# A change to a kernel

A Trainium2 kernel in raw Bass. Each change is traced through the code before it is run; then its result is given, and at the end why.

## The inputs

From the reference program:

~~~python
D_MODEL = 1024
BATCH = 1
SEQ = 512
DEPTH = 2
N_META = 16
GRID_W = 64
Q_BLOCK = 128
HEAD_DIM = 64
A_HEADS = D_MODEL // 256
A_VDIM = 2 * HEAD_DIM
B_HEADS = D_MODEL // 128
B_KV_HEADS = 2
C_HEADS = D_MODEL // 64
C_KV_HEADS = 2
WINDOW = 128
D_FF = 4 * D_MODEL
REL_BUCKETS = 32
REL_MAX_DIST = 128
REL_HEADS = A_HEADS + C_HEADS
ROPE_THETA = 10000.0
ROPE_AXIS_DIM = HEAD_DIM // 2
EPS = 1e-6
NEG_INF = -1e30
N_EVEN = (DEPTH + 1) // 2
N_ODD = DEPTH // 2
A_Q = A_HEADS * 2 * HEAD_DIM
A_K = A_HEADS * 2 * HEAD_DIM
A_V = A_HEADS * A_VDIM
B_Q = B_HEADS * HEAD_DIM
B_K = B_KV_HEADS * HEAD_DIM
B_V = B_KV_HEADS * HEAD_DIM
EVEN_SPLITS = (A_Q, A_Q + A_K, A_Q + A_K + A_V, A_Q + A_K + A_V + B_Q, A_Q + A_K + A_V + B_Q + B_K)
EVEN_IN = A_Q + A_K + A_V + B_Q + B_K + B_V
EVEN_MIX = A_HEADS * A_VDIM + B_HEADS * HEAD_DIM
C_Q = C_HEADS * HEAD_DIM
C_K = C_KV_HEADS * HEAD_DIM
ODD_SPLITS = (C_Q, C_Q + C_K)
ODD_IN = C_Q + 2 * C_K
ODD_MIX = C_HEADS * HEAD_DIM
def setup_inputs(seed=0):
    out = dict(first_inputs(seed))
    for name, value in second_inputs(seed + 1).items():
        if name != "x":
            out[name + "_2"] = value
    return out
def setup_inputs(seed=0):
    import zlib
    import numpy as np
    out = dict(_drawn_inputs(seed))
    spreads = {}
    factors = {'qk_norm': 8.0,
     'sinks': 8.0,
     'g_mix_2': 3.339,
     'a_re_2': 200.0,
     'a_im_2': 77.696,
     'log_dt_2': 95.704,
     'b_re_2': 148.32,
     'b_im_2': 155.528,
     'c_re_2': 154.752,
     'c_im_2': 137.104,
     'g_ffn_2': 3.1}
    for name, (base, spread) in spreads.items():
        noise = np.random.default_rng([zlib.crc32(name.encode()), seed]).standard_normal(out[name].shape)
        drawn = base * np.exp(spread * noise) if base else spread * noise
        out[name] = __import__('jax').numpy.asarray(drawn.astype(out[name].dtype))
    for name, factor in factors.items():
        out[name] = (out[name] * factor).astype(out[name].dtype)
    return out
~~~

## The kernel

This version passes the check below. Parts that the changes do not touch are left out, as marked.

~~~python
from contextlib import ExitStack, contextmanager
import math
import numpy as np
import concourse.bass as bass
from concourse import mybir
F32 = mybir.dt.float32
F32R = mybir.dt.float32r
I32 = mybir.dt.int32
ALU = mybir.AluOpType
ACT = mybir.ActivationFunctionType
AX_X = mybir.AxisListType.X
ds = bass.ds
P = 128
D_MODEL = 1024
SEQ = 512
N_META = 16
LEN = SEQ + N_META
HALF = LEN // 2
LEAD = 512 - HALF
DT = D_MODEL // P
# ... lines 21 to 29 left out
BIAS_W = 928
# ... lines 31 to 33 left out
BAND_W = LEAD_2 + 3 * P
FIRST_W = LEAD_2 + 2 * P
# ... lines 36 to 42 left out
SUPER = 8
GROUPS_HEADS = [(g, hd) for g in range(3) for hd in range(4)]
# ... lines 45 to 50 left out
def shape_constants():
# ... lines 52 to 63 left out
    rows = np.concatenate([np.repeat(np.arange(8), 64), np.zeros(N_META)]).astype(np.float32)
    cols = np.concatenate([np.tile(np.arange(64), 8), np.zeros(N_META)]).astype(np.float32)
# ... lines 66 to 80 left out
    def __init__(self, eng, sems, split=False):
        self.split = split
        self.eng, self.sems, self.n, self.i, self.per = eng, sems, {}, None, {}
    def at(self, name, back=0):
        v = self.n.get(name, 0) - back
        assert v > 0, name
        if self.i is None or not self.per.get(name, 0):
            return v
        v = self.i * self.per[name] + v
        if self.split:
            v = self.eng.to_reg(v)
            self.eng.wait_ge(self.sems[name], 1)
        return v
    def due(self, name, back=0):
        return self.n.get(name, 0) > back
    def up(self, name, by=1):
        self.saw(name, by)
        return by
    def saw(self, name, by=1):
        self.n[name] = self.n.get(name, 0) + by
    @contextmanager
    def loop(self, turns, per):
        before = dict(self.n)
# ... lines 104 to 123 left out
    def __init__(self, name, step, steps, body, peel=0, tail=0, order=None, **more):
        self.order = order
        self.name, self.step, self.steps, self.body, self.peel = name, step, steps, body, peel
# ... lines 127 to 132 left out
        self.tiles, self.units = len(step) * body, units.pop()
# ... lines 134 to 136 left out
        at = self.peel * self.body
# ... lines 138 to 152 left out
def transposed_blocks_program(nc, a, out):
# ... lines 154 to 189 left out
    for n, (g, hd) in enumerate(GROUPS_HEADS):
# ... lines 191 to 222 left out
    with ctx:
        def sb(stack, name, shape, dt=F32):
            return stack.enter_context(nc.sbuf_tensor(name, shape, dt))[tuple(slice(None) for _ in shape)]
# ... lines 226 to 229 left out
        ident = sb(ctx, "ident", [P, P])
# ... lines 231 to 237 left out
        stat = sb(ctx, "stat", [P, RING, 8])
# ... lines 239 to 243 left out
        eps, lam_neg, subln, eps_sq = (small[:, n:n + 1] for n in range(4))
# ... lines 245 to 250 left out
        with ExitStack() as s:
            probs_1 = sb(s, "probs_1", [P, RING, 2, LEN])
            probsT_1 = sb(s, "probsT_1", [P, 2, 2, 4, P])
            square_a = sb(s, "square_a", [P, 2, P])
        sb(ctx, "hn_space", [P, 2 * DT * LEN])
        with ExitStack() as s:
            qkv_e = sb(s, "qkv_e", [P, 18, LEN])
            mix_e_hi = sb(s, "mix_e_hi", [P, DT, LEN], F32R)
            mix_e_lo = sb(s, "mix_e_lo", [P, DT, LEN], F32R)
            vtok_e = sb(s, "vtok_e", [P, 5, 5 * P])
            bias_a = sb(s, "bias_a", [P, 4, BIAS_W])
            kx_e = sb(s, "kx_e", [P, 2, LEN])
            zeros = sb(s, "zeros", [P, LEN])
# ... lines 264 to 269 stand in the diff
            rot_e = sb(s, "rot_e", [P, 5, LEN])
            root_e = sb(s, "root_e", [P, 2, LEN])
        with ExitStack() as s:
            sb(s, "pad_x", [P, 34 * LEN])
            xin = sb(s, "xin", [P, 4, D_MODEL])
            meta_in = sb(s, "meta_in", [N_META, D_MODEL])
            rows = sb(s, "rows", [P, P])
# ... lines 277 to 309 left out
        with ExitStack() as s:
            qkv_o = sb(s, "qkv_o", [P, 10, LEN])
            sb(s, "align_o", [P, 96])
            mix_o_hi = sb(s, "mix_o_hi", [P, DT, SEQ], F32R)
            mix_o_lo = sb(s, "mix_o_lo", [P, DT, SEQ], F32R)
# ... lines 315 to 318 left out
            keys_o = sb(s, "keys_o", [P, 2, 2 * BAND_W + 2 * FIRST_W])
# ... lines 320 to 372 left out
        acc = [ctx.enter_context(nc.psum_tensor(f"acc{b}", [P, 2, 512], F32))[:, :, :] for b in range(2)]
        both = ctx.enter_context(nc.psum_tensor("tps", [P, 2, 512], F32))[:, :, :]
        tps = [both[:, b, :] for b in range(2)]
        ops_ = [ctx.enter_context(nc.psum_tensor(f"ops{b}", [P, 512], F32))[:, :] for b in range(2)]
        bias_d = nc.dram_tensor("bias_d", [20, N_REL], F32).ap()
        band_d = nc.dram_tensor("band_d", [20, 512], F32).ap()
        bias_a_d = nc.dram_tensor("bias_a_d", [4, P, BIAS_W], F32).ap()
# ... lines 380 to 385 left out
        sems = {n: ctx.enter_context(nc.semaphore(n)) for n in (
# ... lines 387 to 395 left out
            "hidden_full", "hidden_hi", "hidden_lo",
            "gate", "gated", "mixed_hi", "mixed_lo",
            "negmax", "exp", "recip", "eps_rows", "scaled", "probs", "p_full", "p_stored", "metas",
# ... lines 399 to 405 stand in the diff
            "result", "result_last", "rstd_tok", "out_act", "out_dve", "done")}
        block = ctx.enter_context(nc.Block())
        rstd_tok = stat[:, 0, 0:4]
# ... lines 409 to 412 left out
        flat = [t.rearrange("p f n -> p (f n)") for t in acc]
        flat_t = both.rearrange("p f n -> p (f n)")
        acc1 = [t[:, LEAD:LEAD + LEN] for t in flat]
# ... lines 416 to 430 left out
        def q_cols(t):
            return (P * t, P) if t < 4 else (SEQ, N_META)
        class Pair:
            joint = False
            def turned_metas(self, bank):
                first, n = (1 if self.differ else 0), (1 if self.differ or self.joint else 2)
                at = (1 + first) * self.nq
                rows = 2 * N_META if self.joint else N_META
                return rows, slice(first, first + n), bank[0:rows, at:at + n * self.nq].rearrange(
# ... lines 440 to 449 stand in the diff
                return self.sums[:, o:o + 1] if self.differ else st[:, 2 + o:3 + o]
        def halves(k, own, other, c, n):
            return [(own if o == k else other)[64 * o:64 * o + 64, c:c + n] for o in range(2)]
        def dense_pair(t, q, keys, meta):
            p = Pair()
# ... lines 455 to 499 stand in the diff
            WINDOWS.append((at, lo * P, (hi - lo) * P))
            at += LEAD_2 + (hi - lo) * P
        for i in range(8):
            for t in range(4):
                p = Pair()
                c0, p.nq = q_cols(t)
                lo, hi = max(t - 1, 0), min(t + 2, 4)
# ... lines 507 to 519 stand in the diff
            g = GROUPS_HEADS[n][0]
            return [g == 0 and b > 0 for b in range(4)]
        def wide(b, prev):
            return 2 * P if prev else P
        def bc(t, n):
            return bass.AP(t.tensor, t.offset, [list(x) for x in t.ap] + [[0, n]])
        def start(eng):
            T = Tally(eng, sems, split=eng is nc.scalar or eng is nc.sync)
            T.ring = {"": 0, "t_": 0, "o_": 0}
            T.unit, T.has_tiles = 0, eng is not nc.sync and eng is not nc.gpsimd
# ... lines 530 to 534 left out
        def result(T, kind=""):
# ... lines 536 to 538 left out
        def others(T, kind=""):
# ... lines 540 to 544 left out
        def _(sp):
            T = start(sp)
            def load(dst, src, name):
                sp.dma_start(dst, src).then_inc(sems[name], T.up(name, 16))
# ... lines 549 to 553 left out
            def units(pj, hooks={}, between={}):
                def emit(m0, n):
                    for at in range(n):
                        at = m0 + at
                        m = pj.order[at] if pj.order else at
                        for t, tl in enumerate(pj.step):
                            for w, c0, k0, kt, _, *more in tl:
# ... lines 561 to 563 left out
                                cols = slice(m * P + c0, m * P + c0 + P) if isinstance(m, int) else ds(m * P + c0, P)
# ... lines 565 to 574 left out
            def setup_loads():
# ... lines 576 to 584 left out
                for j in range(CHUNK):
                    with nc.allow_non_contiguous_dma(reason="512 numbers, once"):
                        load(d_chunk[16 * j:16 * j + 16, :], a["d_skip_2"][0].rearrange("g c -> c g"), "lam")
            def swap_heads():
                T.saw("swap_ready", 5)
                sp.wait_ge(sems["swap_ready"], T.at("swap_ready"))
                for q in range(4):
                    r = 32 * q
                    load(rot_e[r:r + 16], qkv_e[r + 16:r + 32, 12:17, :], "rot_in")
                    load(rot_e[r + 16:r + 32], qkv_e[r:r + 16, 12:17, :], "rot_in")
            def bias_a_load():
# ... lines 596 to 601 stand in the diff
                     bass.AP(band_d.tensor, band_d.offset + (4 + hs) * 512 + (P - 1, 2 * P - 1)[n % 2],
                             [[512, 4], [-1, P], [1, w]]), "bands_out")
            def ssm_loads():
                T.saw("vecs")
                sp.wait_ge(sems["vecs"], T.at("vecs"))
                load(rows2[0:16, :], a["a_re_2"][0].rearrange("(j g) p -> j (g p)", g=2), "ssm_par")
                load(rows2[32:48, :], a["a_im_2"][0].rearrange("(j g) p -> j (g p)", g=2), "ssm_par")
                load(ldt[64:80, :], a["log_dt_2"].rearrange("a (j g) -> (a j) g", g=2), "ssm_par")
                for ri, n in enumerate(("re", "im")):
                    load(b_in[:, ri], a[f"b_{n}_2"][0].rearrange("(j g) p c -> (g p) j c", g=2), "ssm_par")
# ... lines 612 to 619 left out
            def bias_c_load(n):
                if n == 0:
                    T.saw("rstd", 3)
                    sp.wait_ge(sems["rstd"], T.at("rstd"))
                    sp.wait_ge(sems["lead_out"], T.at("lead_out"))
                    sp.wait_ge(sems["bands_out"], T.at("bands_out"))
# ... lines 626 to 630 left out
            def rest_of_x():
                load_x(1)
                sp.wait_ge(sems["x_rest"], T.at("x_rest"))
# ... lines 634 to 654 left out
            def ends_load(ri):
                for k in (0, 1):
                    if ri == 0:
                        T.saw(f"ends_out{k}", 4 * 16)
                        sp.wait_ge(sems[f"ends_out{k}"], T.at(f"ends_out{k}"))
# ... lines 660 to 662 left out
            def load_p():
                T.saw("rstd")
                sp.wait_ge(sems["rstd"], T.at("rstd"))
# ... lines 666 to 670 left out
            for q in (1, 3):
                T.saw("out_dve")
                sp.wait_ge(sems["out_dve"], T.at("out_dve"))
                load(out[q * P:(q + 1) * P, :], out_sb[:, q, :], "done")
        @block.gpsimd
        def _(pool):
# ... lines 677 to 682 left out
            def lows(first, end):
                n = first
# ... lines 685 to 687 left out
                turns = (end - n) // 4
                with T.loop(turns, {"hi": 4, "lo": 4}):
                    for s in range(4):
                        low(s, s % 2)
                for n in range(n + 4 * turns, end):
# ... lines 693 to 699 stand in the diff
                        nc.gpsimd.tensor_scalar(a.dest, a.dest, a.squares, None, ALU.mult).then_inc(
                            sems["scaled"], T.up("scaled"))
                    T.saw("recip")
                    pool.wait_ge(sems["recip"], T.at("recip"))
                    st = stat[0:p.nq, s % RING]
                    S = probs_1[0:p.nq, s % RING, 0, 0:p.width]
                    nc.gpsimd.tensor_scalar(S, S, st[:, 4:5], None, ALU.mult).then_inc(
                        sems["scaled"], T.up("scaled"))
            before_even_out = even_in.count + even_last.count + 1
            before_odd_out = sum(x.count for x in order[:order.index(odd_out)]) + 1
            lows(0, before_even_out)
            normalise(B_PAIRS)
            lows(before_even_out, before_odd_out)
            normalise(C_PAIRS)
            lows(before_odd_out, N_UNITS)
        @block.tensor
        def _(pe):
            T = start(pe)
            mm = nc.tensor.matmul
            def open_(kind=""):
                b = take(T, kind)
                if T.due(f"{kind}stored{b}"):
                    pe.wait_ge(sems[f"{kind}stored{b}"], T.at(f"{kind}stored{b}"))
# ... lines 723 to 754 left out
            def unit_ahead(src, parts, wait_for):
                x_hi, x_lo, width = src
# ... lines 757 to 770 left out
            def unit(b, kt, k0, src, first, last, ready=None, again=False, ahead=None, begun=None):
                x_hi, x_lo, width = src
# ... lines 773 to 799 left out
            def project(pj, source=None, ready=None, after_first=None, after={}, after_tile=None, ahead=None, begun=None):
# ... lines 801 to 803 left out
                def emit(m0, n):
                    for m in range(n):
                        for t, tl in enumerate(pj.step):
# ... lines 807 to 812 left out
                            for u, (w, c0, k0, kt, src, *_) in enumerate(tl):
                                last = u == len(tl) - 1
# ... lines 815 to 848 left out
            def attend(pairs, metaT, fill, drain):
# ... lines 850 to 852 left out
                def scores(s):
                    p = pairs[s]
                    if s and pairs[s - 1].differ and not p.differ:
                        T.saw("kswap_in", 5 * 16)
                        pe.wait_ge(sems["kswap_in"], T.at("kswap_in"))
                        T.saw("vmeta_in", 32)
                        pe.wait_ge(sems["vmeta_in"], T.at("vmeta_in"))
                    free = 2 * s if p.wide else 2 * s - 2
                    if s == 0:
                        for kind in ("stored0", "stored1"):
# ... lines 863 to 874 stand in the diff
                        for kind in ("t_stored0", "t_stored1"):
                            pe.wait_ge(sems[kind], T.at(kind))
                    pe.wait_ge(sems["probs"], probs_0 + s + 1)
                    if not p.differ:
                        pe.wait_ge(sems["scaled"], scaled_0 + p.scaled)
# ... lines 880 to 882 left out
                    unit = ident[0:p.nq, 0:p.nq]
                    _, which, to = p.turned_metas(ops_[p.b])
                    if p.joint:
                        both_heads = probs_1[0:p.nq, s % RING].rearrange("p o n -> p (o n)")
                        nc.tensor.transpose(to[:, 0, :], both_heads[:, SEQ:SEQ + 2 * N_META], unit)
                    for o in (1,) if p.differ else (0, 1):
                        S = probs_1[0:p.nq, s % RING, o, :]
                        if not p.joint:
# ... lines 891 to 911 stand in the diff
                        turn(s - LAG)
                    if 0 <= s - LAG - 1 < n:
                        values(s - LAG - 1)
# ... lines 915 to 1004 left out
            def head_sums(n):
                def sums():
# ... lines 1007 to 1041 left out
            pe.wait_ge(sems["kswap_in"], T.at("kswap_in"))
# ... lines 1043 to 1048 left out
            def chunk_ends():
# ... lines 1050 to 1053 left out
                for ri, kind in ((0, "t_"), (1, "o_")):
                    for f in range(2):
                        b = open_(kind)
                        bank = (tps, ops_)[ri][b]
# ... lines 1058 to 1098 left out
                pe.wait_ge(sems["roped"], T.at("roped"))
# ... lines 1100 to 1223 left out
        def _(act):
# ... lines 1225 to 1245 left out
            def project(pj, duty=None, own=(), first=None):
                at_first = [first]
                last = []
# ... lines 1249 to 1275 left out
            def stored(b):
# ... lines 1277 to 1280 left out
            def squares(m, n, second, fresh=None):
# ... lines 1282 to 1329 left out
            def attend(pairs, metaT):
                n, last_square, ring_0 = len(pairs), None, T.ring["o_"]
                stored_0, full_0 = (T.n.get(k, 0) for k in ("s_stored", "p_full"))
                def squares_of(s):
                    a, b = pairs[s], (ring_0 + s) % 2
                    act.wait_ge(sems[f"o_stored{b}"], T.at(f"o_stored{b}", 1))
                    fn(square_a[0:a.nq, s % 2, :], a.dest, ACT.Square, accum_out=a.squares).then_inc(
                        sems["head_sums"], T.up("head_sums"))
                def exponentials(s, o):
                    p = pairs[s]
                    st = stat[0:p.nq, s % RING]
                    S = probs_1[0:p.nq, s % RING, o, 0:p.width]
                    act.wait_ge(sems["s_stored"], stored_0 + 2 * s + o + 1)
                    fn(S, S, ACT.Exp, bias=st[:, o:o + 1], scale=-1.0, accum_out=p.den(st, o)).then_inc(
                        sems["exp"], T.up("exp"))
                def copies(s):
                    p = pairs[s]
                    act.wait_ge(sems["p_full"], full_0 + s + 1)
                    first, k = 1 if p.differ else 0, len(p.tiles[0])
# ... lines 1349 to 1356 stand in the diff
                        src, dst = (x.rearrange("p o k q -> p o (k q)") for x in (src, dst))
                    elif p.differ:
                        src, dst = (x.rearrange("p o k q -> p (o k) q") for x in (src, dst))
                    fn(dst, src, ACT.Copy).then_inc(sems["p_stored"], T.up("p_stored"))
                for s in range(n + LAG):
# ... lines 1362 to 1371 left out
                    if last_square and s == last_square + 2:
                        T.saw("eps_rows")
                        act.wait_ge(sems["eps_rows"], T.at("eps_rows"))
                        fn(dens[:, 3], dens[:, 3], ACT.Sqrt, bias=zeros[:, 0:1], scale=1.0 / 128).then_inc(
# ... lines 1376 to 1378 left out
            def tokens_first(vtok, places):
                for c in places:
                    b = result(T, "t_")
                    act.wait_ge(sems[f"t_full{b}"], T.at(f"t_full{b}"))
                    fn(vtok[:, 0:4, c:c + P], tps[b].rearrange("p (s q) -> p s q", q=P), ACT.Copy).then_inc(
# ... lines 1384 to 1386 left out
                    fn(vtok[0:N_META, 4, c:c + P], tps[b][0:N_META, 0:P], ACT.Copy).then_inc(
# ... lines 1388 to 1407 left out
            fn(small[:, 6:7], eps, ACT.Sqrt).then_inc(sems["metas"], T.up("metas"))
# ... lines 1409 to 1438 left out
            def token_stats():
                for out in (rstd[:, 0:SEQ], rstd[:, SEQ:LEN]):
                    b = result(T, "o_")
                    act.wait_ge(sems[f"o_full{b}"], T.at(f"o_full{b}"))
                    fn(out, ops_[b][:, 0:out.shape[1]], ACT.Copy).then_inc(sems[f"o_stored{b}"], T.up(f"o_stored{b}"))
                T.saw("rstd")
            def even_duty(m, s, t, b):
                if m <= 4:
                    stored(b)
                    fn(sq[:, m % 2, :], qkv_e[:, 12 + m, :], ACT.Square).then_inc(
                        sems["head_square"], T.up("head_square"))
                if 1 <= m <= 5:
                    x = m - 1
                    if x >= 2:
                        T.saw("swap_ready")
                        act.wait_ge(sems["swap_ready"], T.at("swap_ready"))
                    for c, w in ((0, HALF), (HALF, HALF)):
                        o = result(T, "o_")
                        act.wait_ge(sems[f"o_full{o}"], T.at(f"o_full{o}"))
                        fn(root_e[:, x % 2, c:c + w], ops_[o][:, 0:w], ACT.Sqrt, bias=eps,
                           scale=1.0 / 64).then_inc(sems[f"o_stored{o}"], T.up(f"o_stored{o}"))
# ... lines 1460 to 1467 left out
                if m == 2:
                    act.wait_ge(sems["bias_out"], T.at("bias_out"))
                    dma(bias_a_d, bass.AP(bias_d.tensor, bias_d.offset + P - 1, [[N_REL, 4], [-1, P], [1, BIAS_W]]),
# ... lines 1471 to 1477 stand in the diff
                    value_rows()
                if m == 8:
# ... lines 1480 to 1482 left out
                if m == 15:
                    act.wait_ge(sems["bias_out"], T.at("bias_out"))
                    T.saw("roped")
                    act.wait_ge(sems["roped"], T.at("roped"))
# ... lines 1487 to 1501 left out
            def mlp(i, *more):
                for half in range(2):
                    def hidden(m, s, t, b):
# ... lines 1505 to 1508 left out
                        fn(tile((mid_hi, mr_hi)[i], m), x, ACT.Copy).then_inc(
# ... lines 1510 to 1557 left out
                    act.wait_ge(sems["sink_key"], T.at("sink_key"))
                for at, k0, n in WINDOWS[2 * m:2 * m + 2]:
                    fn(keys_o[:, 0, at:at + LEAD_2], k_o[:, SEQ:SEQ + LEAD_2], ACT.Copy).then_inc(
                        sems["keys_packed"], T.up("keys_packed"))
                    fn(keys_o[:, 0, at + LEAD_2:at + LEAD_2 + n], k_o[:, k0:k0 + n], ACT.Copy).then_inc(
                        sems["keys_packed"], T.up("keys_packed"))
            def query_duty(m, s, t, b):
                if m == 0:
                    act.wait_ge(sems["keys_packed"], T.at("keys_packed"))
                    swap_keys(keys_o[:, 1, :], keys_o[:, 0, :])
                    T.saw("cleared", 2)
                    act.wait_ge(sems["cleared"], T.at("cleared"))
                    tokens_first(vtok_o, (0,))
                if m == 6:
                    fn(small[:, 6:7], small[:, 6:7], ACT.Exp, scale=0.0).then_inc(sems["metas"], T.up("metas"))
# ... lines 1573 to 1603 left out
                    act.wait_ge(sems["roped"], T.at("roped"))
# ... lines 1605 to 1611 left out
            def group_exponentials(n):
                g, hd = GROUPS_HEADS[n]
                for b, prev in enumerate(group_keys(n)):
# ... lines 1615 to 1617 left out
                    S = probs_2[:, b, 0:wide(b, prev)]
# ... lines 1619 to 1656 left out
                act.wait_ge(sems["weights"], T.at("weights"))
# ... lines 1658 to 1661 left out
                act.wait_ge(sems["weights"], T.at("weights"))
# ... lines 1663 to 1788 left out
                        fn(small[:, 6:7], eps, ACT.Sqrt).then_inc(sems["metas"], T.up("metas"))
# ... lines 1790 to 1808 left out
        def _(dve):
            T = start(dve)
            v = nc.vector
            def step(ins):
                ins.then_inc(sems["dve"], T.up("dve"))
                dve.wait_ge(sems["dve"], T.at("dve"))
# ... lines 1815 to 1867 left out
                    dve.wait_ge(sems["bias_in"], T.at("bias_in"))
# ... lines 1869 to 1871 left out
            def odd_keys(m, s, t, b):
                dve.wait_ge(sems[f"full{b}"], T.at(f"full{b}"))
                to = qkv_o[:, DT + 1, :] if m else k_o[:, 0:LEN]
# ... lines 1875 to 1896 left out
            def attend(pairs, last_unit):
                n = len(pairs)
                turned_0, full_0 = T.n.get("p_full", 0), [T.n.get(f"s_full{o}", 0) for o in range(2)]
                def tops(s):
# ... lines 1901 to 1903 left out
                    for o in range(2):
                        dve.wait_ge(sems[f"s_full{o}"], full_0[o] + s + 1)
                        bank = flat[o][:, LEAD:] if p.wide else acc[s % 2][:, o, :]
                        v.tensor_tensor_reduce(probs_1[0:p.nq, s % RING, o, 0:p.width], bank[0:p.nq, 0:p.width],
                                               p.bias[o], 1.0, 3e38, ALU.add, ALU.min,
                                               stat[0:p.nq, s % RING, o:o + 1]).then_inc(
                            sems["s_stored"], T.up("s_stored"))
                def shares(s):
# ... lines 1912 to 1915 left out
                    if not p.differ:
                        v.reciprocal(st[:, 4:6], st[:, 2:4]).then_inc(sems["recip"], T.up("recip"))
                        dve.wait_ge(sems["recip"], T.at("recip"))
                        S = probs_1[0:p.nq, s % RING, 1, 0:p.width]
                        v.tensor_scalar(S, S, st[:, 5:6], None, ALU.mult).then_inc(sems["probs"], T.up("probs"))
                        return
                    S = [probs_1[0:p.nq, s % RING, o, 0:p.width] for o in range(2)]
                    step(v.reciprocal(st[:, 5:6], p.den(st, 1)))
                    step(v.scalar_tensor_tensor(st[:, 6:7], st[:, 5:6], lam_neg[0:p.nq], p.den(st, 0), ALU.mult, ALU.mult))
                    v.scalar_tensor_tensor(S[1], S[1], st[:, 6:7], S[0], ALU.mult, ALU.add).then_inc(
                        sems["probs"], T.up("probs"))
                def outputs(s):
# ... lines 1928 to 1941 stand in the diff
                last_output = None
                for s in range(n + LAG + 1):
                    if 0 <= s - LAG - 1 < n:
                        outputs(s - LAG - 1)
                        if pairs[s - LAG - 1].differ and not pairs[s - LAG].differ:
# ... lines 1947 to 1953 left out
                    if last_output and s == last_output + 2:
# ... lines 1955 to 1957 left out
                        v.tensor_tensor(dens[:, 3], dens[:, 3], dens[:, 2], ALU.add).then_inc(
                            sems["eps_rows"], T.up("eps_rows"))
                    if last_output and s == last_output + 4:
                        T.saw("head_norms")
                        dve.wait_ge(sems["head_norms"], T.at("head_norms"))
                        v.reciprocal(dens[:, 3], dens[:, 3]).then_inc(sems["head_norms"], T.up("head_norms"))
# ... lines 1964 to 2213 left out
            for _ in range(2):
                b = others(T, "o_")
                dve.wait_ge(sems[f"o_stored{b}"], T.at(f"o_stored{b}"))
# ... lines 2217 to 2220 left out
            def even_tile(m, s, t, b):
# ... lines 2222 to 2225 left out
                elif x < 8:
                    dve.wait_ge(sems[f"full{b}"], T.at(f"full{b}"))
                    v.tensor_tensor(qkv_e[:, x, 0:N_META], acc1[b][:, SEQ:LEN], rstd[:, SEQ:LEN], ALU.mult).then_inc(
                        sems["dve"], T.up("dve"))
                    store(v.tensor_tensor(qkv_e[:, x, N_META:LEN], real(acc1[b]), real(rstd), ALU.mult), b)
                else:
                    by_rstd(qkv_e)(x, s, t, b)
                if m == 0:
                    gain_products()
                    bias_rows((0, 512))
# ... lines 2236 to 2242 stand in the diff
                    for _ in range(2):
                        o = others(T, "o_")
                        dve.wait_ge(sems[f"o_stored{o}"], T.at(f"o_stored{o}"))
                    step(v.reciprocal(root_e[:, x % 2, :], root_e[:, x % 2, :]))
                    g = gains[:, 64:65] if x < 4 else gains[:, 65:66]
                    q = qkv_e[:, 12 + x, :]
                    v.scalar_tensor_tensor(q, q, g, root_e[:, x % 2, :], ALU.mult, ALU.mult).then_inc(
                        sems["swap_ready"], T.up("swap_ready"))
                if m == 7:
                    lambdas()
                if 9 <= m <= 13:
                    if m == 9:
                        T.saw("rope_in", 16)
                        dve.wait_ge(sems["rope_in"], T.at("rope_in"))
                        T.saw("rot_in", 8 * 16)
                        dve.wait_ge(sems["rot_in"], T.at("rot_in"))
# ... lines 2259 to 2262 left out
                    if m == 13:
                        ins.then_inc(sems["roped"], T.up("roped"))
# ... lines 2265 to 2270 left out
                    step(v.tensor_scalar(lam_neg, lam_neg, -LAM_INIT, None, ALU.add))
                if m == 14:
                    T.saw("bias_out", 32)
# ... lines 2274 to 2281 stand in the diff
            def last_keys():
                T.saw("hi")
                T.saw("lo")
# ... lines 2285 to 2287 left out
                k = qkv_e[:, 7, :]
                c = HALF - N_META
                v.tensor_tensor(k[:, 0:N_META], flat_t[:, 512 + c:512 + HALF], rstd[:, SEQ:LEN], ALU.mult).then_inc(
# ... lines 2291 to 2335 left out
            v.memset(k_o[:, LEN:LEN + 16], 0.0).then_inc(sems["sink_key"], T.up("sink_key"))
            for t in (vtok_o[:, 4, :], metaT_o[:]):
                v.memset(t, 0.0).then_inc(sems["cleared"], T.up("cleared"))
# ... lines 2339 to 2371 left out
            def scan():
                S = state[:, :, :, 1:].rearrange("p r j (c i) -> p r j c i", i=SUPER)
# ... lines 2374 to 2386 left out
                first = [repeat(a_pow[:, ri, :, 0], [2], 1, [SUPER]) for ri in range(2)]
# ... lines 2388 to 2395 left out
                carry = [bc(S[:, ri, :, 0:n, n], n) for ri in range(2)]
# ... lines 2397 to 2444 left out
                dve.wait_ge(sems["rot_in"], T.at("rot_in"))
# ... lines 2446 to 2448 left out
                v.tensor_tensor(x, x, rot_s[:], ALU.subtract).then_inc(sems["roped"], T.up("roped"))
            def group_tops(n):
                g, hd = GROUPS_HEADS[n]
# ... lines 2452 to 2470 left out
            def group_outputs(n):
                g, hd = GROUPS_HEADS[n]
# ... lines 2473 to 2533 left out
                    sems["weights"], T.up("weights"))
# ... lines 2535 to 2544 left out
                    sems["weights"], T.up("weights"))
# ... lines 2546 to 2550 left out
            def combine(part):
                for n in (2 * part, 2 * part + 1):
                    hd, g = n // 3, n % 3
# ... lines 2554 to 2751 left out
~~~

## The check

Each version is built for the chip and then run in the instruction-level simulator with its race detector on. The run must end, and the outputs must be finite and agree with the reference within bounds. A version can fail by a data race, a semaphore race, a deadlock, NaN or inf, wrong values, a read of memory that it has not written, or a refusal by the build. The simulator fills memory that was never written with NaN and refuses most reads of bytes that still belong to an earlier tile.

## Change 1, to the kernel above

~~~diff
--- before.py
+++ after.py
@@ -264,6 +264,8 @@
             dens = sb(s, "dens", [P, 4, 5, 4])
             vm_e = sb(s, "vm_e", [P, 2, P])
             metaT_e = sb(s, "metaT_e", [P, 2, 2, P])
+            q_meta = sb(s, "q_meta", [P, 5 * P])
+            bias_m = sb(s, "bias_m", [P, LEN])
         with ExitStack() as s:
             sb(s, "pad_e", [P, 18 * LEN])
             rope = sb(s, "rope", [P, 2, LEN])
@@ -399,7 +401,7 @@
             "dve", "act",
             "ident_in", "head_norms", "head_sums", "consts", "ends_out0", "ends_out1", "x_in", "x_rest", "meta_in", "vec_in", "vecs", "ssm_par", "ssm_tab", "ssm_out", "ssm_kern",
             "bias_rows", "bias_out", "bias_a_out", "bands_out", "lead_out", "bias_in", "lam", "lam_sum", "tok_root", "diag",
-            "sink_key", "cleared", "rope_in", "swap_ready", "rot_in", "roped", "kswap_in", "keys_packed", "vmeta_in",
+            "sink_key", "cleared", "rope_in", "swap_ready", "rot_in", "roped", "kswap_in", "keys_packed", "vmeta_in", "q_metas",
             "mixer_ready", "h_scaled", "pos_in", "tab_in", "u_ready", "u_out", "u_in", "state_in", "scanned",
             "y_gated", "y_ready", "y_split", "square2", "sumsq2", "attended", "weights", "share_hi", "share_lo", "sel_round", "p_in", "p_split",
             "s_full0", "s_full1", "s_stored", "combined", "group_exp",
@@ -440,10 +442,9 @@
                     "p (o q) -> p o q", o=n)
             def carried(self, bank):
                 at = 4 * P - len(self.carry) * P
-                for tiles in self.carry:
-                    for a, hd, c in tiles:
-                        yield a, bank[:, at:at + a.nq], hd, slice(c, c + a.nq)
-                        at += a.nq
+                for a in self.carry:
+                    yield a, bank[:, at:at + P]
+                    at += P
             differ = False
             carry = ()
             def den(self, st, o):
@@ -455,45 +456,81 @@
             c0, p.nq = q_cols(t)
             p.wide, p.width = True, LEN
             p.q = [q[64 * o:64 * o + 64, c0:c0 + p.nq] for o in range(2)]
-            p.keys = [(c, HALF, keys(c, HALF)) for c in (0, HALF)]
+            p.products = [(o, slice(0, p.nq), c, HALF, p.q[o], keys(c, HALF)[o], True, True)
+                          for c in (0, HALF) for o in range(2)]
             p.meta = meta
             p.tiles = [[x + P * k for k in range(4)] for x in ((0, N_META) if meta else (N_META, N_META))]
             return p
         out_a = qkv_e[:, 8:12, :].rearrange("p a b -> p (a b)")[:, 0:16 * P].rearrange("p (n d) -> p n d", d=P)
         A_PAIRS = []
         for hd in range(4):
-            for t in range(5):
+            for t in range(4):
                 p = dense_pair(t, qkv_e[:, hd, :], lambda c, n, hd=hd: [
                     qkv_e[64 * o:64 * o + 64, 4 + hd, c:c + n] for o in range(2)], 0)
-                c0 = 384 - P * t if t < 4 else 400
+                c0 = 384 - P * t
                 p.differ = True
-                p.sums, p.squares = dens[0:p.nq, 0:2, t, hd], dens[0:p.nq, 3, t, hd:hd + 1]
-                p.bias = [bias_a[0:p.nq, hd, c0:c0 + LEN]] * 2
-                p.v = [[vtok_e[:, k, hd * P:(hd + 1) * P] for k in range(4)] + [vtok_e[:, 4, hd * P:(hd + 1) * P]]]
-                p.dest = out_a[:, 4 * hd + t, :] if t < 4 else qkv_e[0:N_META, 17, hd * P:(hd + 1) * P]
+                p.sums, p.squares = dens[:, 0:2, t, hd], dens[:, 3, t, hd:hd + 1]
+                p.bias = [bias_a[:, hd, c0:c0 + LEN]] * 2
+                p.v = [[vtok_e[:, k, hd * P:(hd + 1) * P] for k in range(5)]]
+                p.dest = out_a[:, 4 * hd + t, :]
+                p.blocks = [(slice(0, P), slice(0, P))]
+                p.mixed = [x[:, hd, P * t:P * t + P] for x in (mix_e_hi, mix_e_lo)]
+                p.part = lambda x: x
                 A_PAIRS.append(p)
+        A_METAS = Pair()
+        A_METAS.wide, A_METAS.width, A_METAS.nq, A_METAS.differ, A_METAS.meta = True, LEN, P, True, 0
+        A_METAS.products = [(o, slice(0, P), c, HALF, q_meta[64 * o:64 * o + 64, hd * P:hd * P + P],
+                             qkv_e[64 * o:64 * o + 64, 4 + hd, c:c + HALF], hd == 0, hd == 3)
+                            for c in (0, HALF) for hd in range(4) for o in range(2)]
+        A_METAS.tiles = [[N_META + P * k for k in range(4)]] * 2
+        A_METAS.sums, A_METAS.squares = dens[:, 0:2, 4, 0], dens[:, 3, 4, 0:1]
+        A_METAS.bias = [bias_m[:]] * 2
+        A_METAS.v = [[vtok_e[:, k, 0:4 * P] for k in range(5)]]
+        A_METAS.dest = qkv_e[:, 17, 0:P]
+        A_METAS.blocks = [(slice(32 * hd, 32 * hd + 32), slice(hd * P, hd * P + P)) for hd in range(4)]
+        A_METAS.mixed = [x[:, 0:4, SEQ:LEN] for x in (mix_e_hi, mix_e_lo)]
+        A_METAS.part = lambda x: x.rearrange("p (h m) -> p h m", m=32)[:, :, 0:N_META]
         B_PAIRS = []
         for i in range(4):
-            for t in range(5):
+            for t in range(4):
                 p = dense_pair(t, qkv_e[:, 12 + i, :], lambda c, n, i=i: [
                     kx_e[0:64, 0, c:c + n] if i // 2 else qkv_e[0:64, 16, c:c + n], kx_e[64:128, 1 - i // 2, c:c + n]], SEQ)
                 p.joint = True
-                p.bias = [zeros[0:p.nq, :]] * 2
+                p.bias = [zeros[:]] * 2
                 vc = 512 + 64 * (i // 2)
                 p.v = [[vtok_e[:, k, vc:vc + 64] for k in range(4)] + [vm_e[:, i // 2, 64 * o:64 * o + 64]]
                        for o in range(2)]
-                c0 = q_cols(t)[0]
-                p.dest = (mix_e_hi[:, 4 + i, c0:c0 + p.nq], mix_e_lo[:, 4 + i, c0:c0 + p.nq])
+                p.sums_of = [(o, slice(64 * o, 64 * o + 64), slice(0, P), slice(0, P)) for o in range(2)]
+                p.part = lambda x: x
+                p.dest = [x[:, 4 + i, P * t:P * t + P] for x in (mix_e_hi, mix_e_lo)]
                 B_PAIRS.append(p)
-        A_TILES = [[(A_PAIRS[5 * hd + t], hd, P * t)] for hd in range(4) for t in range(4)]
-        A_TILES.append([(A_PAIRS[5 * hd + 4], hd, SEQ) for hd in range(4)])
-        for j in range(6, 20):
-            n = 1 if j % 5 < 4 else 3
-            B_PAIRS[j].carry, A_TILES = A_TILES[:n], A_TILES[n:]
-        assert not A_TILES
+        B_METAS = Pair()
+        B_METAS.wide, B_METAS.width, B_METAS.nq, B_METAS.meta = True, LEN, P, SEQ
+        B_METAS.products = []
+        for o in range(2):
+            q = q_meta[:, 4 * P + 64 * o:4 * P + 64 * o + 64]
+            even, odd = (kx_e if o else qkv_e)[0:64, 0 if o else 16, :], kx_e[64:128, 1 - o, :]
+            for c, w in ((0, HALF), (HALF, SEQ - HALF), (SEQ, N_META)):
+                B_METAS.products += [(o, slice(0, 64), c, w, q[0:64], even[:, c:c + w], True, True),
+                                     (o, slice(64, 128), c, w, q[64:128],
+                                      odd[:, (c + N_META) % LEN:(c + N_META) % LEN + w], True, True)]
+        B_METAS.tiles = [[P * k for k in range(4)]] * 2
+        B_METAS.bias = [zeros[:]] * 2
+        B_METAS.v = [[vtok_e[:, k, 512 + 64 * o:576 + 64 * o] for k in range(5)] for o in range(2)]
+        B_METAS.sums_of = [(o, slice(64 * x, 64 * x + 64), slice(64 * x, 64 * x + 32), slice(64 * o, 64 * o + 32))
+                           for o in range(2) for x in range(2)]
+        B_METAS.part = lambda x: x.rearrange("p (v c) -> p v c", v=2)[:, :, 0:32].rearrange(
+            "p v (j m) -> p v j m", j=2)
+        B_METAS.dest = [x[:, 4:8, SEQ:LEN].rearrange("p (v j) m -> p v j m", j=2) for x in (mix_e_hi, mix_e_lo)]
+        waiting = A_PAIRS[:15] + [A_METAS, A_PAIRS[15]]
+        A_PAIRS.insert(12, A_METAS)
+        B_PAIRS.insert(12, B_METAS)
+        for j, n in zip(range(6, 17), (1, 2, 2, 2, 2, 2, 1, 2, 1, 1, 1)):
+            B_PAIRS[j].carry, waiting = waiting[:n], waiting[n:]
+        assert not waiting
         scaled = 0
         for p in A_PAIRS + B_PAIRS:
-            p.scaled = scaled = scaled + (0 if p.differ else 1) + sum(len(tiles) for tiles in p.carry)
+            p.scaled = scaled = scaled + (0 if p.differ else 1) + len(p.carry)
         C_PAIRS, WINDOWS, at = [], [], 0
         for t in range(4):
             lo, hi = max(t - 1, 0), min(t + 2, 4)
@@ -507,13 +544,16 @@
                 n = (hi - lo) * P
                 p.wide, p.width = False, LEAD_2 + n
                 p.q = [qkv_o[64 * o:64 * o + 64, i, c0:c0 + p.nq] for o in range(2)]
-                p.keys = [(0, p.width, halves(i // 4, keys_o[:, 0, :], keys_o[:, 1, :], WINDOWS[t][0], p.width))]
+                keys = halves(i // 4, keys_o[:, 0, :], keys_o[:, 1, :], WINDOWS[t][0], p.width)
+                p.products = [(o, slice(0, P), 0, p.width, p.q[o], keys[o], True, True) for o in range(2)]
                 b0 = BAND_W if t == 0 else 0
                 p.bias = [bias_c[:, 2 * i + o, b0:b0 + p.width] for o in range(2)]
                 p.meta, p.tiles = 0, [[LEAD_2 + P * k for k in range(hi - lo)]] * 2
                 vc = 64 * (i // 4)
                 p.v = [[vtok_o[:, k, vc:vc + 64] for k in range(lo, hi)] + [vtok_o[:, 4, vc:vc + 64]]] * 2
-                p.dest = (mix_o_hi[:, i, c0:c0 + P], mix_o_lo[:, i, c0:c0 + P])
+                p.sums_of = [(o, slice(64 * o, 64 * o + 64), slice(0, P), slice(0, P)) for o in range(2)]
+                p.part = lambda x: x
+                p.dest = [x[:, i, c0:c0 + P] for x in (mix_o_hi, mix_o_lo)]
                 p.scaled = len(C_PAIRS) + 1
                 C_PAIRS.append(p)
         def group_keys(n):
@@ -596,6 +636,10 @@
                 T.saw("bias_a_out", 16)
                 sp.wait_ge(sems["bias_a_out"], T.at("bias_a_out"))
                 load(bias_a[:], bias_a_d.rearrange("h p c -> p h c"), "bias_in")
+                T.saw("cleared", 4)
+                sp.wait_ge(sems["cleared"], T.at("cleared"))
+                for hd in range(4):
+                    load(bias_m[32 * hd:32 * hd + N_META, :], bias_a_d[hd, 0:N_META, 400:400 + LEN], "bias_in")
             def spread_bands(n):
                 hs, at, w = 4 * (n // 2), (0, 3 * P)[n % 2], (3 * P, 2 * P)[n % 2]
                 load(bands_d[hs:hs + 4, :, at:at + w],
@@ -693,7 +737,7 @@
                     low(n % 4, n % 2)
             def normalise(pairs):
                 for s, p in enumerate(pairs):
-                    for a, _, hd, _ in p.carried(ops_[0]):
+                    for a, _ in p.carried(ops_[0]):
                         if not T.n.get("head_norms"):
                             T.saw("head_norms", 2)
                             pool.wait_ge(sems["head_norms"], T.at("head_norms"))
@@ -863,12 +907,16 @@
                             pe.wait_ge(sems[kind], T.at(kind))
                     if free > 0:
                         pe.wait_ge(sems["s_stored"], stored_0 + free)
-                    for x, (c, w, keys) in enumerate(p.keys):
-                        for o in range(2):
-                            bank = flat[o][:, LEAD:] if p.wide else acc[s % 2][:, o, :]
-                            ins = mm(bank[0:p.nq, c:c + w], p.q[o], keys[o], start=True, stop=True)
-                            if x == len(p.keys) - 1:
-                                ins.then_inc(sems[f"s_full{o}"], T.up(f"s_full{o}"))
+                    if p is A_METAS:
+                        T.saw("q_metas", 2)
+                        pe.wait_ge(sems["q_metas"], T.at("q_metas"))
+                    left = [sum(x[0] == o for x in p.products) for o in range(2)]
+                    for o, rows, c, w, q, keys, first, last in p.products:
+                        bank = flat[o][:, LEAD:] if p.wide else acc[s % 2][:, o, :]
+                        ins = mm(bank[rows, c:c + w], q, keys, start=first, stop=last)
+                        left[o] -= 1
+                        if not left[o]:
+                            ins.then_inc(sems[f"s_full{o}"], T.up(f"s_full{o}"))
                 def turn(s):
                     p = pairs[s]
                     if s == 0:
@@ -891,21 +939,25 @@
                             nc.tensor.transpose(to[:, o - which.start, :], S[:, p.meta:p.meta + N_META], unit)
                         for k, c in enumerate(p.tiles[o]):
                             ins = nc.tensor.transpose(tps[o][:, k * P:k * P + p.nq], S[:, c:c + P], unit)
-                    for a, to, _, _ in p.carried(ops_[p.b]):
-                        ins = nc.tensor.transpose(to, a.dest, ident[0:a.nq, 0:a.nq])
+                    for a, to in p.carried(ops_[p.b]):
+                        ins = nc.tensor.transpose(to, a.dest, ident[:])
                     ins.then_inc(sems["p_full"], T.up("p_full"))
                 def values(s):
                     p = pairs[s]
                     pe.wait_ge(sems["p_stored"], copied_0 + s + 1)
                     b, last = p.b, len(p.tiles[0])
-                    for k in range(last + 1):
-                        for o in (1,) if p.differ else (0, 1):
-                            x = probsT_1[:, s % 2, o, k, 0:p.nq] if k < last else (
-                                metaT[:, s % 2, 0 if p.joint else o, 0:p.nq])
-                            if p.differ:
-                                ins = mm(ops_[b][0:p.nq, 0:P], x, p.v[0][k], start=k == 0, stop=k == last)
-                            else:
-                                ins = mm(ops_[b][64 * o:64 * o + 64, 0:p.nq], p.v[o][k], x, start=k == 0, stop=k == last)
+                    def weights(o, k):
+                        return probsT_1[:, s % 2, o, k, :] if k < last else metaT[:, s % 2, 0 if p.joint else o, :]
+                    if p.differ:
+                        for k in range(last + 1):
+                            v = p.v[0][k]
+                            ins = mm(ops_[b][:, 0:v.shape[1]], weights(1, k), v, start=k == 0, stop=k == last)
+                    else:
+                        for sums in (p.sums_of[n:n + 2] for n in range(0, len(p.sums_of), 2)):
+                            for k in range(last + 1):
+                                for o, rows, queries, to in sums:
+                                    ins = mm(ops_[b][rows, to], p.v[o][k], weights(o, k)[:, queries],
+                                             start=k == 0, stop=k == last)
                     close(ins, b, "o_")
                 for s in range(n + LAG + 1):
                     if 0 <= s - LAG < n:
@@ -1349,8 +1401,8 @@
                     b = others(T, "o_")
                     rows, which, meta = p.turned_metas(ops_[b])
                     fn(metaT[0:rows, s % 2, which, 0:p.nq], meta, ACT.Copy).then_inc(sems["metas"], T.up("metas"))
-                    for _, x, hd, c in p.carried(ops_[b]):
-                        fn(mix_e_hi[:, hd, c], x, ACT.Copy, scale=subln).then_inc(sems["metas"], T.up("metas"))
+                    for a, x in p.carried(ops_[b]):
+                        fn(a.mixed[0], a.part(x), ACT.Copy, scale=subln).then_inc(sems["metas"], T.up("metas"))
                     src = both.rearrange("p o (k q) -> p o k q", q=P)[:, first:, 0:k, 0:p.nq]
                     dst = probsT_1[:, s % 2, first:, 0:k, 0:p.nq]
                     if p.nq == P:
@@ -1471,7 +1523,7 @@
                         "bias_a_out")
                 if 6 <= m <= 10:
                     if m == 6:
-                        T.saw("cleared", 3)
+                        T.saw("cleared", 4)
                         act.wait_ge(sems["cleared"], T.at("cleared"))
                     tokens_first(vtok_e, ((4, 0, 1, 2, 3)[m - 6] * P,))
                 if m == 11:
@@ -1928,14 +1980,16 @@
                     p = pairs[s]
                     b = result(T, "o_")
                     dve.wait_ge(sems[f"o_full{b}"], T.at(f"o_full{b}"))
-                    O = ops_[b][:, 0:p.nq]
                     if p.differ:
-                        v.tensor_copy(p.dest, ops_[b][0:p.nq, 0:P]).then_inc(sems[f"o_stored{b}"], T.up(f"o_stored{b}"))
+                        for rows, cols in p.blocks:
+                            ins = v.tensor_copy(p.dest[rows], ops_[b][rows, cols])
+                        ins.then_inc(sems[f"o_stored{b}"], T.up(f"o_stored{b}"))
                     else:
                         hi, lo = p.dest
+                        O = p.part(ops_[b][:, 0:P])
                         step(v.tensor_copy(hi, O))
-                        for _, x, hd, c in p.carried(ops_[b]):
-                            v.scalar_tensor_tensor(mix_e_lo[:, hd, c], x, subln, mix_e_hi[:, hd, c].bitcast(F32),
+                        for a, x in p.carried(ops_[b]):
+                            v.scalar_tensor_tensor(a.mixed[1], a.part(x), subln, a.mixed[0].bitcast(F32),
                                                    ALU.mult, ALU.subtract).then_inc(sems["dve"], T.up("dve"))
                         v.tensor_tensor(lo, O, hi.bitcast(F32), ALU.subtract).then_inc(
                             sems[f"o_stored{b}"], T.up(f"o_stored{b}"))
@@ -2236,7 +2290,7 @@
                 if m == 1:
                     bias_rows((1024,))
                     band_rows()
-                    for t in (vtok_e[:, 4, :], vm_e[:], metaT_e[:]):
+                    for t in (vtok_e[:, 4, :], vm_e[:], metaT_e[:], bias_m[:]):
                         v.memset(t, 0.0).then_inc(sems["cleared"], T.up("cleared"))
                 if 1 <= m <= 5:
                     x = m - 1
@@ -2274,8 +2328,17 @@
                     dve.wait_ge(sems["bias_out"], T.at("bias_out"))
                     v.memset(zeros[:], 0.0).then_inc(sems["dve"], T.up("dve"))
                     v.memset(dens[:], 1.0).then_inc(sems["dve"], T.up("dve"))
+                    step(v.memset(q_meta[:], 0.0))
+                    v.tensor_copy(q_meta[:, 4 * P:].rearrange("p (v c) -> p v c", v=2)[:, :, 0:32].rearrange(
+                        "p v (j m) -> p v j m", j=2),
+                        qkv_e[:, 12:16, SEQ:LEN].rearrange("p (v j) m -> p v j m", j=2)).then_inc(
+                        sems["q_metas"], T.up("q_metas"))
             project(even_in, even_tile)
-            T.saw("bias_in", 16)
+            b = (T.ring[""] - 1) % 2
+            dve.wait_ge(sems[f"stored{b}"], T.at(f"stored{b}"))
+            v.tensor_copy(bass.AP(q_meta.tensor, q_meta.offset, [list(q_meta.ap[0]), [P + 32, 4], [1, N_META]]),
+                          qkv_e[:, 0:4, SEQ:LEN]).then_inc(sems["q_metas"], T.up("q_metas"))
+            T.saw("bias_in", 5 * 16)
             dve.wait_ge(sems["bias_in"], T.at("bias_in"))
             for _ in range(10):
                 others(T, "t_")
~~~

### Trace

1. Hunks in order.
- SBUF: adds `q_meta` [P, 640] and `bias_m` [P, 528], 4672 B per partition.
- Semaphores: adds `q_metas`.
- `carried`: now yields one [P, 128] block per carried pair.
- Pair lists: `A_PAIRS` and `B_PAIRS` lose their four t=4 members each. `A_METAS` and `B_METAS` go in at index 12. `carry` and `scaled` counts are rebuilt.
- C pairs: `products`, `sums_of` and `part` replace `keys`.
- SP: waits `cleared` 4, then issues four DMAs into `bias_m`.
- GpSimd: the loop header in `normalise` unpacks two values.
- PE: `scores` runs over `products`; `values` runs over `sums_of` or, for differ pairs, a `v` that is 512 wide only for `A_METAS`.
- ACT: carry copies use `a.mixed[0]`; `cleared` 3 becomes 4.
- DVE: `outputs` uses `blocks` and `part`; a memset of `bias_m`, fills of `q_meta`, and `bias_in` 16 becomes 80.

2. Space. The total cannot be formed because many allocations are left out. Printed sizes put `q_meta` 9344 floats past offset 34·LEN of its stack, where other stacks overlay; the overlay's remaining lines are left out, so nothing is concluded.

3. Is the `q_meta` layout right for A? The destination AP steps P+32 = 160, so head hd lands at column 128·hd + 32·hd + m. The slice `hd*P:hd*P+P` therefore has only columns 32hd..32hd+15 nonzero. Accumulating four heads puts head hd in rows 32hd..+15. `start` is at hd 0 and `stop` at hd 3, separately for each o and c. With LEAD 248, columns 248..511 and 512..775 lie in one bank each. No group clears another's bits.

4. B metas. Columns 512+64o hold two 32-wide query blocks, the upper 16 of each zero. Even keys are real-first. Odd keys are metas-first, as the joint transpose `[:, SEQ:SEQ + 2 * N_META]` implies. `(c + N_META) % LEN` gives starts 16, 280 and 0 with widths 264, 248 and 16, so it stays inside 528. The outputs use rows 0..63 and 64..127, which are different quadrants, and every matmul starts and stops alone. The second and third pieces share a bank at disjoint columns, and clearing bits leaves data alone, as the Trainium skill's PSUM page states.

5. Can stale metas leak? `B_METAS` writes `metaT[0:16, s%2, 0:2]`. Rows 16..31 of slot 0 keep a joint pair's probabilities. Their partner rows are `vtok_e[16:, 4]`, memset to 0, so they multiply finite numbers by zero.

6. PSUM columns in `ops_`. Joint metas use 128..255 and two carries use 256..511. At j=12 the non-joint metas use 128..383 and one carry uses 384..511. The carry counts 1,2,2,2,2,2,1,2,1,1,1 sum to 17, matching `waiting` (15+1+1). `A_METAS` values cover all 512 columns after `p_stored`, behind the metas copy on ACT. They fit.

7. Counts. DVE raises `cleared` four times, and ACT and SP both wait for 4. `bias_in` receives 16 + 4·16 = 80 and DVE waits for 5·16. `q_metas` is raised twice and PE waits for 2 before `A_METAS`. Slice 400..927 fits BIAS_W 928. Rows not loaded stay zero from the memset.

8. `outputs` for `A_METAS`: four `tensor_copy` instructions take rows 32hd..+31 and columns hd·128..+127 into `qkv_e[:, 17, 0:128]`; only the last increments, on one in-order engine. The transposed carry splits as (h, 32), keeping 16, which matches `mixed` [P, 4, 16]. The unused `dens` entries start at 1.0.

9. The pair count changed from 20 + 20 to 17 + 17. Which code indexes by position? PE, ACT and DVE run `attend` over one joined list: `if s and pairs[s - 1].differ and not p.differ` only makes sense there. They use `s % RING` with B starting at s=17. GpSimd calls `normalise(B_PAIRS)` and has `for s, p in enumerate(pairs)`, starting at 0. It then takes `stat[0:p.nq, s % RING]` and `probs_1[0:p.nq, s % RING, 0, ...]`.

10. Do the two numberings agree? Before, the offset was 20, so agreement needs RING to divide 20. RING's value is left out. The divisors are 1, 2, 4, 5, 10 and 20, and 17 is a multiple only of 1. RING 1 would have one slot for scores of s and the transpose of s−LAG, contrary to the ring's use across stages. With 4, B pair j lives in slot (j+1)%4 and GpSimd touches j%4. With 5, it lives in (j+2)%5.

11. First trip, j=0. GpSimd waits for the first `recip`, raised for s=17, but reads `stat[:, 0, 4:5]`. The printed code writes column 4 only through `v.reciprocal(st[:, 4:6], ...)` for non-differ pairs, and A pairs use `st[:, 5]` and `st[:, 6]`; `rstd_tok` covers columns 0..3. Unless an unseen line fills it, this reads NaN and multiplies it into probabilities of another pair's slot.

12. Next trips, RING 4. After `scaled` from j=0, PE's `turn(17)` passes `scaled_0 + p.scaled` and transposes slot 1, head 0, unscaled. GpSimd at j=1, after `recip` of pair 18, reads and writes that same slot 1, head 0. PE's wait covers j=0's increment only, and GpSimd waits on nothing from `turn(17)`. Read and write are unordered. With RING 5, j=2 likewise rewrites slot 2, which pair 17 occupies.

13. Middle trip, j=6: carried scaling uses `a.dest` and `a.squares`, with no ring index, so it is sound. The main scaling repeats the mismatch. Last trip, j=16 at s=33: slots 0 against 1 with RING 4. The C call starts its own list at 0, so it agrees there.

14. Weighing: the layouts and counts close, but GpSimd normalises the wrong ring slot in every B pair. The unordered accesses between GpSimd and PE (and DVE's refills of the slot) arise on every schedule. The stale column at j=0 may show NaN earlier, depending on lines not printed; wrong values would follow if neither were reported. The forecast is a data race on `probs_1`, with NaN as the nearest alternative.

Verdict before the run: it fails with a data race (chance of passing: 5 in 100).

### Result

The version read memory that it had not written, or went out of bounds.

~~~text
RuntimeError: Attempt to read data for sbuf tensor stat (id: 18) accessed memory that's uninitialized
~~~

## Trying a fix

Steps 9 to 11 found this. The uninitialized read of `stat` is the first trip's `st[:, 4:5]` in `normalise`: slot 0 instead of `17 % RING`. GpSimd's numbering has to start at `len(A_PAIRS)` for `B_PAIRS`, and stay at 0 for `C_PAIRS`.

~~~diff
--- before.py
+++ after.py
@@ -737,5 +737,5 @@
                     low(n % 4, n % 2)
             def normalise(pairs):
-                for s, p in enumerate(pairs):
+                for s, p in enumerate(pairs, len(A_PAIRS) if pairs is B_PAIRS else 0):
                     for a, _ in p.carried(ops_[0]):
                         if not T.n.get("head_norms"):
~~~

With 17 as the start, GpSimd reads the reciprocal and probabilities of the pair whose `recip` it awaited, and `scaled` again covers that slot for PE, whatever `RING` is. No count, order or space changes. The remaining risk is a fault hidden behind the early stop: the `q_meta` overlay, the four copies under one increment, or left-out code that still relies on 20 pairs. The printed layouts and counts close, so a pass is more likely than not. Chance of passing: 77 in 100.

The patched version passed the check.

The patched version passed, which bears out the slot mismatch and shows that no further fault behind the early stop fails this check; it was not run on a chip. The patch cures the fault: it alters only the ring index, adds no wait, and gives up no overlap and no part of the change. `normalise(C_PAIRS)` keeps its start at 0, so no other printed place needs mending.

## Why change 1 failed

Engines that share a ring slot through `s % RING` have to count from the same place modulo `RING`; the rule comes from the code. Before the change the B offset was 20, which a suitable `RING` (its value is not printed) divides. The call of `attend` over the joined list is not printed either; that B starts at `len(A_PAIRS)` is inferred from the tests on `pairs[s - 1].differ`, and the pass of the patched version agrees with it. That the check fails a read of unwritten memory is its own rule. A chip would be harmed too: GpSimd scales another slot's probabilities, and `scaled` lets PE transpose the intended head while it may be unnormalised.

The trace in hindsight. Steps 9 to 11 reached the cause and even the exact read, `stat[:, 0, 4:5]`. Step 11 then said it "reads NaN", and step 14 ranked a data race first "with NaN as the nearest alternative". That ranking is the false step: the stated check lists a read of memory that the version has not written as its own failure, and this is GpSimd's first ring read in `normalise`, before any wrong-slot write it makes. The earlier event ends the run, so it should have been ranked first. The race of step 12 belongs to later trips, which the failing run did not reach.

Step 2's 9344 floats is right: it is the sum of the printed sizes from `vtok_e` to `metaT_e`, 3200 + 3712 + 1056 + 528 + 80 + 256 + 512. Step 4 is wrong that columns 512+64o hold "two 32-wide query blocks, the upper 16 of each zero": the copy into `q_meta[:, 4 * P:]` puts two 16-wide blocks in the first 32 of each 64 columns and leaves the upper 32 zero, which does not change the step's conclusion.

The patched version keeps the layout and removes the slot mismatch, and with it step 12's race.

To carry over. When a change alters the length of a list that several engines walk with a ring index, check that each engine starts its count at the same place modulo the ring; then ask whether the first wrong slot was ever written before looking for races.
